# A change to a kernel

A Trainium2 kernel in raw Bass. Each change is traced through the code before it is run; then its result is given, and at the end why.

## The inputs

From the reference program:

~~~python
D_MODEL = 1024
BATCH = 1
SEQ = 512
DEPTH = 1
GRID_W = 64
CTX_LEN = 256
N_MOD = 6
DIFF_HEADS = 4
DIFF_DH = 64
DIFF_VD = 2 * DIFF_DH
ATTN_WIDTH = DIFF_HEADS * DIFF_VD
HY_WIDTH = D_MODEL - ATTN_WIDTH
HY_ORDER = 2
HY_DIRS = 2
HY_EMB_DIM = 33
HY_BANDS = (HY_EMB_DIM - 1) // 2
HY_FILTER_ORDER = 64
HY_DECAY_TARGET = 1e-2
HY_FAST_DECAY_PCT = 0.3
HY_SLOW_DECAY_PCT = 1.5
Q_COLS = DIFF_HEADS * 2 * DIFF_DH
K_COLS = Q_COLS
V_COLS = ATTN_WIDTH
HY_COLS = (HY_ORDER + 1) * HY_WIDTH
IN_COLS = Q_COLS + K_COLS + V_COLS + HY_COLS
MIX_WIDTH = ATTN_WIDTH + HY_WIDTH
D_FF = 2816
SHORT_CONV = 3
ROPE_BASE = 10000.0
QBLOCK = 128
EPS = 1e-6
F32 = jnp.float32
MEM_LEN = 256
MIX_WIDTH_2 = D_MODEL
HGRN_WIDTH = MIX_WIDTH_2 // 2
MLSTM_WIDTH = MIX_WIDTH_2 - HGRN_WIDTH
HGRN_HEADS = 4
HGRN_HEAD_DIM = HGRN_WIDTH // HGRN_HEADS
MLSTM_HEADS = 4
MLSTM_HEAD_DIM = MLSTM_WIDTH // MLSTM_HEADS
CONV_WIDTH = 5
XATTN_HEADS = 4
XATTN_HEAD_DIM = D_MODEL // XATTN_HEADS
CHUNK = 64
def setup_inputs(seed=0):
    out = dict(first_inputs(seed))
    for name, value in second_inputs(seed + 1).items():
        if name != "x":
            out[name + "_2"] = value
    return out
def setup_inputs(seed=0):
    import zlib
    import numpy as np
    out = dict(_drawn_inputs(seed))
    spreads = {}
    factors = {'norm_mix': 8.0,
     'norm_ffn': 8.0,
     'lam_q1': 8.0,
     'lam_k1': 8.0,
     'lam_q2': 3.715,
     'lam_k2': 24.747,
     'subln': 8.0,
     'hy_conv_b': 8.0,
     'hy_freq': 8.0,
     'hy_norm': 8.0,
     'ffn_conv_b': 8.0,
     'norm_xattn_2': 8.0,
     'norm_mem_2': 7.825,
     'hgrn_norm_2': 2.779,
     'mlstm_conv_b_2': 8.0,
     'mlstm_norm_2': 3.15,
     'norm_mlp_2': 6.518}
    for name, (base, spread) in spreads.items():
        noise = np.random.default_rng([zlib.crc32(name.encode()), seed]).standard_normal(out[name].shape)
        drawn = base * np.exp(spread * noise) if base else spread * noise
        out[name] = __import__('jax').numpy.asarray(drawn.astype(out[name].dtype))
    for name, factor in factors.items():
        out[name] = (out[name] * factor).astype(out[name].dtype)
    return out
~~~

## The kernel

This version passes the check below. Parts that the changes do not touch are left out, as marked.

~~~python
import math
from contextlib import ExitStack
import concourse.bass as bass
from concourse import mybir
import numpy as np
F32 = mybir.dt.float32
I32 = mybir.dt.int32
ALU = mybir.AluOpType
ACT = mybir.ActivationFunctionType
AX = mybir.AxisListType.X
P = 128
D = 1024
L = 512
# ... lines 14 to 16 left out
NT = L // P
HEADS = 4
# ... lines 19 to 80 left out
def job_plan():
# ... lines 82 to 133 left out
    for n, kind in enumerate(slabs2):
# ... lines 135 to 141 left out
        if n % 3 == 2:
            h = 2 * (n // 3)
            if last:
                j += [f"ho_{h}", f"ho_{h + 1}", f"{kind}_2", f"norm_ho_{h}", "acol", "br_0_f", "br_0_b", "gcol", f"{kind}_3", f"norm_ho_{h + 1}"]
            else:
                j += [f"ho_{h}", f"ho_{h + 1}", f"norm_ho_{h}", f"norm_ho_{h + 1}"]
    for h in range(-1, HEADS):
        if h >= 0:
            j += [f"num_{h}_f_{p}" for p in range(2)]
        if h + 1 < HEADS:
            j += [f"g_{h + 1}_{t}" for t in range(NT)]
# ... lines 153 to 192 left out
def slab_plan():
# ... lines 194 to 202 left out
    s += [(f"in2", n, f"{k}_3") for n, k in enumerate(["hq", "ff", "fb"] + PROJECTIONS)]
# ... lines 204 to 225 left out
def norm_plan():
# ... lines 227 to 232 left out
    out, at = {}, 0
    for name, k in n:
        out[name] = (at, k)
        at += 0 if name == "norm_mlp" else k
# ... lines 237 to 257 left out
def two_blocks(nc, io, out_dram):
# ... lines 259 to 267 left out
    with ExitStack() as ctx:
# ... lines 269 to 271 left out
        def sem(name):
            if name not in sems:
                sems[name] = ctx.enter_context(nc.semaphore(name))
            return sems[name]
# ... lines 276 to 280 left out
        arena = sb("arena", [P, TILES * 512 + GAP])
# ... lines 282 to 310 left out
        def tile(a):
            return arena[:, word_of(a):word_of(a) + 512]
# ... lines 313 to 370 left out
        hc_lo, hc_hi = (parts(n, a, 4).rearrange("p a c -> p (a c)").rearrange("p (k t) -> p k t", k=KD)
                        for n, a in (("hc_lo", 52), ("hc_hi", 78)))
        mix_lo, mix_hi = parts("mix_lo", 62, 8), parts("mix_hi", 46, 8)
        xn, xn_lo, xn_hi = tiles(48, 8), parts("xn_lo", 48, 8), parts("xn_hi", 58, 8)
        xq_in, xq_lo, xq_hi = tiles(70, 8), parts("xq_lo", 70, 8), parts("xq_hi", 48, 8)
        mlp_hi = parts("mlp_hi", 70, 8)
        ff_lo, ff_hi = parts("ff_lo", 16, FFH[0]), parts("ff_hi", 32, FFH[0])
        ffa = [tile(28 + n) for n in range(4)]
        hx = tiles(0, 8)
        hx_hi, hx_lo = parts("hx_hi", 62, 8), parts("hx2_lo", 0, 8)
        W_hi_in2 = [parts(f"weights_hi_in2_{a}", a, 8).rearrange("p a c -> p (a c)") for a in (46, 54)]
        q2, kf, kb, Fc, Gc = (words(a, 2048) for a in (8, 12, 16, 20, 24))
        lff, lfb = words(28, 2048), words(32, 2048)
        AB = [(words(28 + 4 * i, 1024), words(30 + 4 * i, 1024)) for i in range(2)]
        S = [words(36 + 5 * i, 2560) for i in range(2)]
        masks_f = words(40, len(LEVELS) * P).rearrange("p (n t) -> p n t", t=P)
        zbuf, ebuf = [tile(36), tile(37)], [tile(38), tile(39)]
        Vh = tiles(46, 4)
        mix2 = tiles(50, 8)
        mq, mk = tiles(58, 4), tiles(70, 4)
        VW = P + 1
        Vm = words(74, NT * HEADS * VW).rearrange("p (j h c) -> p j h c", j=NT, h=HEADS)
        mk_raw = tiles(54, 4)
        wgate = words(44, 1024).rearrange("p (k c) -> p k c", k=KD)
        wgate_hi, wgate_lo = (parts("wgate_" + n, a, 2).rearrange("p a c -> p (a c)").rearrange("p (k c) -> p k c", k=KD)
                              for n, a in (("hi", 82), ("lo", 44)))
        xg_hi = parts("xg_hi", 54, 8)
        xg_lo = [parts("xg_lo_26", 26, 6)[:, k, :] for k in range(6)] + [parts("xg_lo_14", 14, 2)[:, k, :] for k in range(2)]
        zg, reset = tile(80), tile(81)
        hrow, mrow = tile(82), tile(83)
        r_mid, r_mix = tile(24), tile(25)
        ho_buf = [tile(81), tile(82)]
        m_ig, m_e, m_lf, m_F, m_a, m_R, m_g = (tile(a) for a in (23, 8, 9, 13, 20, 21, 17))
        acol = tile(16)
        mD_b = [[tile(41)] + [tile(24 + n) for n in range(NT - 1, 0, -1)], [tile(62 + n) for n in range(NT)]]
        def mD(h, c):
            return mD_b[h % 2] if c == "b" else [tile(24 + n) for n in range(NT)]
        m_t, m_h = tile(29), [tile(28), tile(30)]
        m_diag = [tile(18), tile(19)]
        br_rows = [[tile(8 + 2 * h + d) for d in range(2)] for h in range(HEADS - 1)]
        limits = words(22, NT * 64).rearrange("p (t r) -> p t r", r=64)
        TILE_PAIRS = (((0, 1), (2, 3)), ((3, 2), (1, 0)))
        S2_f, S2_b = tiles(32, 4), [tiles(66, 4), tiles(36, 4)]
# ... lines 414 to 419 stand in the diff
                        for n, a in (("hm_lo", 20), ("hm_hi", 24)))
        vmem = words(32, 2 * D).rearrange("p (t e) -> p t e", t=2)
        qx = tiles(36, 8)
        xk_rows = words(58, 2 * D).rearrange("p (t e) -> p t e", t=2)
        pT = tiles(44, 2)
        pbuf = [tile(46), tile(47)]
        ao_lo, ao_hi = parts("ao_lo", 24, 8), parts("ao_hi", 16, 8)
        sq_lo, sq_hi = parts("sq_lo", 16, MH), parts("sq_hi", 32, MH)
        relu = [tile(a) for a in range(58, 62)]
        rsq = [tile(80), tile(81)]
        psum_full = sem("psum_full")
        psum_free = [sem(f"psum_free{b}") for b in range(8)]
        w_landed = [sem("w_landed0"), sem("w_landed1")]
        sq_ready, sq_used, sq_added = sem("sq_ready"), sem("sq_used"), sem("sq_added")
        rstd_ready, normed = sem("rstd_ready"), sem("normed")
        def full(eng, name):
            eng.wait_ge(psum_full, jobs[name] + 1)
            return PS[jobs[name] % 8]
        def done(eng, name):
            eng.wait_ge(psum_full, jobs[name] + 1)
        def free(ins, name):
            ins.then_inc(psum_free[jobs[name] % 8], 1)
        def evicted(eng, name):
            eng.wait_ge(psum_free[jobs[name] % 8], jobs[name] // 8 + 1)
        def conditions(s):
            return 2 if s < 4 else 1
        def loaded(eng, name, parts_=1):
            eng.wait_ge(sem("ld_" + name), 16 * parts_)
        w_hi, w_lo = sem("w_hi"), sem("w_lo")
        x_hi, x_lo = sem("x_hi"), sem("x_lo")
        def slab_halves(kind, n):
            words_ = FFH[n // 4] * 256 if kind == "down" else 4096
            s = slabs[kind, n][0] % 2
            return [(s, 0, words_ // 2), (s, words_ // 2, words_)]
        def landings(s):
            return 32 * sum(slab_list[t][:2] not in COLUMN_SLABS for t in range(s % 2, s + 1, 2))
        high_parts = {n: [parts(f"weights_hi_in2_{n}_{a}", a, 4) for a in homes] for n, homes in HIGH_HOMES.items()}
        def high_half(kind, n, i):
            if kind == "in2" and n in HIGH_HOMES:
                return high_parts[n][i].rearrange("p a c -> p (a c)")
            s, a, b = slab_halves(kind, n)[i]
            return high(kind, n)[:, a:b]
        def ring_columns(kind, n, m):
# ... lines 463 to 476 left out
        for name, (first, n) in norms.items():
            if name == "norm_mid":
                sq_list += [(pair, k, n) for k in range(n) for pair in ("norm_mid", "norm_mix2")]
            elif name not in ("norm_x", "norm_mix2"):
# ... lines 481 to 503 left out
        def _(sp):
# ... lines 505 to 525 left out
            def slab(kind, n, w, c0):
# ... lines 527 to 529 left out
                elif (kind, n) == ("mod", 2):
# ... lines 531 to 606 left out
            for h in range(1, HEADS):
                for d in range(2):
                    sp.dma_start(br_rows[h - 1][d], gate_rows[32 * d + h].partition_broadcast(P)).then_inc(sem(f"ld_br{h}{d}"), 16)
# ... lines 610 to 613 left out
            for t in range(NT):
                evicted(sp, f"g_{HEADS - 1}_{t}")
# ... lines 616 to 639 left out
        def _(pe):
# ... lines 641 to 704 left out
            def split_product(name, w, m, op, x2, width=L, order=range(KD)):
                ps = begin(name)
                c = slice(P * m, P * m + P)
                for n, k in enumerate(order):
# ... lines 709 to 712 left out
            def together(banks, wh, wl, x2, ready_hi, ready_lo, done_one, middle=None, at=KD, width=L, lows=0):
                for k in range(KD):
                    if k == at:
# ... lines 716 to 729 left out
            def first_products(kind, op, x2, width=L, middle=None, at=KD, lows=0):
                w = split_slab(kind, 0)
                hi, lo = (lambda k, m, w_=w_: w_[:, k, P * m:P * m + P] for w_ in w)
                together([open_bank(f"{kind}_{m}") for m in range(4)], hi, lo, x2,
                         lambda k: pe.wait_ge(x_hi, operand_no[op, k] + 1), lambda k: operand(op, k), end, middle, at, width, lows)
# ... lines 735 to 791 left out
            halves = [slice(64 * e, 64 * e + 64) for e in range(2)]
# ... lines 793 to 833 left out
            def token_product(name, t, op, hi, lo, w):
                ps = begin(name)
                c = slice(P * t, P * t + P)
# ... lines 837 to 853 left out
            for m in range(HEADS):
# ... lines 855 to 857 left out
                elif m % 2:
# ... lines 859 to 922 left out
            for o in range(2):
# ... lines 924 to 939 left out
                for m in range(HC):
                    for d, c in enumerate(("Zre", "Zim")):
                        ps = begin(f"{c}_{o}_{m}")
                        f = slice(512 * d + P * m, 512 * d + P * m + P)
# ... lines 944 to 968 left out
            first_products("out", "mix", (mix_hi, mix_lo), middle=lambda: norm_sum("norm_hy"), at=4, lows=4)
# ... lines 970 to 1019 left out
            cols = [slice(P * m, P * m + P) for m in range(HC)]
# ... lines 1021 to 1040 left out
            for n, kind in enumerate(["ff", "fb"]):
# ... lines 1042 to 1054 left out
            def level(hp, lev):
# ... lines 1056 to 1061 left out
                elif lev:
# ... lines 1063 to 1066 left out
                for e in range(2):
# ... lines 1068 to 1072 left out
                    if lev == 512:
# ... lines 1074 to 1080 left out
                        continue
# ... lines 1082 to 1086 left out
            def gate_columns():
                pe.wait_ge(sem("gate_a"), 2)
                ps = begin("acol")
# ... lines 1090 to 1092 left out
                for d, c in enumerate("fb"):
# ... lines 1094 to 1102 left out
            def projection(n, kind, m):
# ... lines 1104 to 1114 left out
                t = slice(P * m, P * m + P)
# ... lines 1116 to 1154 left out
            def state_output(h, d):
                c = "fb"[d]
                for p, pair in enumerate(TILE_PAIRS[d]):
                    ps = begin(f"num_{h}_{c}_{p}")
                    for i in pair:
                        sources = range(i + 1) if d == 0 else range(NT - 1, i - 1, -1)
                        out_ = ps[:, VW * (i % 2):VW * (i % 2) + VW]
                        for j in sources:
                            if d == 0:
                                pe.wait_ge(sem("S_ready"), NT * h + j + 1)
                            else:
                                evicted(pe, f"g_{h}_{j}")
# ... lines 1167 to 1174 left out
            for h in range(-1, HEADS):
                if h >= 0:
                    state_output(h, 0)
                if h + 1 < HEADS:
                    pe.wait_ge(sem("mqk_ready"), HC + h + 2)
                    for t in range(NT):
                        ps = begin(f"g_{h + 1}_{t}")
# ... lines 1182 to 1186 left out
            first_products("out2", "mix2", (mix2_hi, mix2_lo), middle=lambda: head_transposed(HEADS - 1), at=KD - 1, lows=KD - 1)
# ... lines 1188 to 1234 left out
            for n in range(XH * NT + 2):
# ... lines 1236 to 1247 left out
                for m, k0, k1 in XQ_PARTS.get(n, ()):
                    ps = begin(f"xq_{4 + m}") if k1 == KD else open_bank(f"xq_{4 + m}")
                    c = slice(P * m, P * m + P)
# ... lines 1251 to 1255 left out
                for m, k0, k1 in XO_PARTS.get(n, ()):
                    w = split_half("xo", 0)
                    ps = begin(f"out3a_{m}") if k1 == KD // 2 else open_bank(f"out3a_{m}")
                    c = slice(P * m, P * m + P)
# ... lines 1260 to 1292 left out
            def mlp_part(first, q):
                for n in range(4):
# ... lines 1295 to 1298 left out
                    if n == 0:
# ... lines 1300 to 1305 left out
                        continue
                    xh, xl = (mlp_hi, xn_lo) if n == 1 else (sq_hi, sq_lo)
                    for m, j in enumerate(js):
                        c = slice(P * m, P * m + P)
# ... lines 1310 to 1322 left out
        def _(act):
            A = nc.scalar.activation
            def copy(out, name, src):
                full(act, name)
                free(A(out, src, ACT.Copy), name)
# ... lines 1328 to 1346 left out
            def split_x(dst, src, bias=None):
                f = ACT.Copy if bias is None else ACT.Identity
                A(dst, src, f, **({} if bias is None else {"bias": bias})).then_inc(x_hi, 1)
            def square_tile(name, k, src, width=L, scale=None):
                i = sq_at[name, k]
                if i >= 2:
# ... lines 1353 to 1355 left out
                    elif pname not in norm_acc:
                        act.wait_ge(sq_used, sq_count[i - 2])
                    elif pk:
# ... lines 1359 to 1361 left out
            def norm_squares(name, src, width=L, before=None):
                at = norm_names.index(name)
                if at and name in norm_acc:
                    done(act, norm_names[at - 1])
# ... lines 1366 to 1369 left out
            def norm_factor(name, width=L, features=D):
# ... lines 1371 to 1374 left out
                free(A(rstd[:, 0:width], ps[:, 0:width], ACT.Ln, scale=1.0 / features, bias=eps[:]), name)
                evicted(act, name)
                A(rstd[:, 0:width], rstd[:, 0:width], ACT.Exp, scale=-0.5).then_inc(rstd_ready, 1)
# ... lines 1378 to 1400 left out
            def decays(o):
                for i in range(8 * o, 8 * o + 8):
                    if i == 2:
                        full(act, "x_parts")
                        free(A(x_parts, PS[jobs["x_parts"] % 8][:], ACT.Copy, scale=1.0 / 32), "x_parts")
# ... lines 1406 to 1412 left out
                    A(dec[i % 2], delta[:, 512 * (2 * o + d):512 * (2 * o + d) + 512], ACT.Exp,
# ... lines 1414 to 1422 left out
            A(lam[:, 0:2], lam[:, 0:2], ACT.Exp).then_inc(sem("lam_exp"), 1)
# ... lines 1424 to 1440 left out
            def heads_out(c, n):
                for m in range(HEADS):
# ... lines 1443 to 1445 left out
                    free(A(raw[:, m, :], ps[:], ACT.Copy), f"{c}_{m}")
# ... lines 1447 to 1457 left out
            def hyena_mid(m):
                ps = full(act, f"hy_{m}")
                A(u[:, m, :], ps[:], ACT.Identity, scale=pc("hy_conv_w", 12 + m), bias=pc("hy_conv_b", m)).then_inc(sem("hy_mid"), 1)
# ... lines 1461 to 1468 left out
            def attention_exp(n):
# ... lines 1470 to 1474 left out
                for m in (1, 0):
# ... lines 1476 to 1479 left out
                    for e in range(2):
                        name = f"s_{h}_{t}_{m}_{e}"
                        ps = full(act, name)
                        A(abuf[n % 2][:, m, 384 * e:384 * e + 384], ps[:, 0:384], ACT.Exp, bias=st[:, 6 + m:7 + m],
# ... lines 1484 to 1547 left out
            def gelu_tiles(half, i, u_, following):
# ... lines 1549 to 1556 left out
                elif following:
                    split_w(*following)
                for n in (2 * u_, 2 * u_ + 1):
# ... lines 1560 to 1568 left out
                    A(f, PS[ja % 8][:], ACT.Identity, scale=w("ffn_conv_w", FK), bias=w("ffn_conv_b", 0)).then_inc(sem("ff_mid"), 1)
# ... lines 1570 to 1606 left out
            free(A(r_mid, ps[:], ACT.Ln, scale=1.0 / D, bias=eps[:]), "norm_mid")
            evicted(act, "norm_mid")
            A(r_mid, r_mid, ACT.Exp, scale=-0.5).then_inc(sem("mid_ready"), 1)
            evicted(act, "norm_mix2")
            A(r_mix, r_mix, ACT.Ln, scale=1.0 / D, bias=eps[:]).then_inc(sem("mix2_log"), 1)
            act.wait_ge(sem("mix2_log"), 1)
            A(r_mix, r_mix, ACT.Exp, scale=-0.5).then_inc(sem("mix2_ready"), 1)
# ... lines 1614 to 1618 left out
            A(zg, zg, ACT.Identity, bias=pc("gate_b"))
            for m in range(HC):
                evicted(act, f"hq_{m}")
                q = q2[:, 512 * m:512 * m + 512]
                A(q, q, ACT.Silu, bias=pc("b_in_2", m))
            log_exp_tables()
            steps = hgrn_steps()
            def own_keys(hp):
# ... lines 1627 to 1630 left out
                c = slice(1024 * hp, 1024 * hp + 1024)
                for dst, src in zip(AB[0], (kf, kb)):
                    A(dst, src[:, c], ACT.Exp).then_inc(sem("own_keys"), 1)
            for d, kind in enumerate(("ff", "fb")):
                for m in range(HC):
# ... lines 1636 to 1639 left out
                    A(zbuf[n % 2], ps[:], ACT.Identity, bias=pc("b_in_2", 4 + n)).then_inc(sem("z_ready"), 1)
                    A(ebuf[n % 2], ps[:], ACT.Abs, bias=pc("b_in_2", 4 + n)).then_inc(psum_free[jobs[f"{kind}_{m}"] % 8], 1)
                    evicted(act, f"{kind}_{m}")
                    A(ebuf[n % 2], ebuf[n % 2], ACT.Exp, scale=-1.0).then_inc(sem("fe"), 1)
                    act.wait_ge(sem("fe"), 2 * n + 1)
                    A(ebuf[n % 2], ebuf[n % 2], ACT.Ln, bias=1.0).then_inc(sem("fe"), 1)
# ... lines 1646 to 1652 left out
            def far_out(h):
# ... lines 1654 to 1660 left out
                free(A(s[:, :, 512:640], pv[:, 1], ACT.Copy), name)
                for g in range(2):
# ... lines 1663 to 1665 left out
                    free(A(sv[:, 2 * g:2 * g + 2, 256 * (1 - g):256 * (1 - g) + 256], ps[:].rearrange("p (j t) -> p j t", j=2),
                           ACT.Copy), name)
            def far_exp(hp, lev, dst, left, right, dl, dr):
                o, l, r = (v.rearrange("p (h j t) -> p h j t", h=2, j=NT)
                           for v in (dst, left[:, 1024 * hp:1024 * hp + 1024], right[:, 1024 * hp:1024 * hp + 1024]))
                def from_ref(h, j, row):
                    c = 4 * (2 * hp + h) + j
                    return A(o[:, h, j, :], l[:, h, j, :], ACT.Exp, scale=-1.0, bias=refs[:, row, c:c + 1])
                if lev == 256:
# ... lines 1675 to 1677 left out
                    return A(o[:, :, 1:4:2, :], r[:, :, 1:4:2, :], ACT.Exp)
# ... lines 1679 to 1681 left out
                A(o[:, :, 2, :], r[:, :, 2, :], ACT.Exp)
                for h in range(2):
                    c = 4 * (2 * hp + h) + 2
                    ins = A(o[:, h, 3, :], r[:, h, 3, :], ACT.Exp, bias=refs[:, dr, c:c + 1])
                return ins
            def decay_exp(hp, lev):
# ... lines 1688 to 1700 left out
                elif lev:
                    act.wait_ge(sem("EA_ready"), near_count(hp, lev))
                    A(A_, A_, ACT.Exp).then_inc(sem("decay_A"), 1)
                    act.wait_ge(sem("EB_ready"), near_count(hp, lev))
                    A(B_, B_, ACT.Exp).then_inc(sem("decay_B"), 1)
# ... lines 1706 to 1708 left out
            def projection_out(n, kind, m):
# ... lines 1710 to 1713 left out
                if kind in ("hg", "mo"):
                    if kind == "mo":
                        act.wait_ge(sem("conv_done"), HC + m + 1)
                    free(A(mix2[:, m + 4 * (kind == "mo"), :], ps[:], ACT.Identity, bias=b), f"{kind}_{m}")
                else:
                    raw_ = mk if kind == "mq" else mk_raw
                    free(A(raw_[:, m, :], ps[:], ACT.Identity, bias=b), f"{kind}_{m}")
                if kind in ("mq", "mk"):
# ... lines 1722 to 1725 left out
                    A(o[:, m, :], raw_[:, m, :], ACT.Identity, scale=pc("mlstm_conv_w_2", 16 + c0 + m),
                      bias=pc("mlstm_conv_b_2", c0 + m)).then_inc(sem("conv_mid"), 1)
# ... lines 1728 to 1731 left out
            def forget_logs():
# ... lines 1733 to 1737 left out
                A(m_e[0:64, :], m_e[0:64, :], ACT.Exp, scale=-1.0).then_inc(sem("g_act"), 1)
                act.wait_ge(sem("g_act"), 4)
                A(m_e[0:64, :], m_e[0:64, :], ACT.Ln, bias=1.0).then_inc(sem("g_act"), 1)
            for n, kind in enumerate(PROJECTIONS):
# ... lines 1742 to 1753 left out
                        projection_out(n, kind, m)
                    for n_, i in SPLIT_AT.get((n, m), ()):
                        if n_ < RING:
                            split_w("in2", n_, (i,))
                        else:
                            split_columns(n_, i)
                    if levels and levels[-1][1] == 512:
                        for e in range(2):
                            far_out(2 * levels[-1][0] + e)
                        if levels[-1][0] == 0:
                            own_keys(1)
                if kind == "hg":
                    for m in range(HC):
                        evicted(act, f"hg_{m}")
                        A(mix2[:, m, :], mix2[:, m, :], ACT.Silu).then_inc(sem("gate_ready"), 1)
                    log_exp_tables()
                if n % 3 == 2:
                    hp = n // 3
                    for h in (2 * hp, 2 * hp + 1):
                        if h == 3:
                            act.wait_ge(sem("gate_m"), 1)
                            A(m_g[0:64, :], m_g[0:64, :], ACT.Exp, scale=-1.0).then_inc(sem("gate_g"), 1)
                        if hp:
                            act.wait_ge(sem("ho_gated"), h - 1)
                        copy(ho_buf[h % 2], f"ho_{h}", PS[jobs[f"ho_{h}"] % 8][:])
                        evicted(act, f"ho_{h}")
                        norm_squares(f"norm_ho_{h}", lambda k: ho_buf[h % 2])
                    if hp == 0:
                        for h in range(2):
                            norm_factor(f"norm_ho_{h}", features=P)
            for n, kind in ((2, "mq"), (3, "mk")):
                for m in range(HC):
                    conv_silu(n, kind, m)
            log_exp_tables()
            projection_out(5, "mo", 2)
            norm_factor("norm_ho_2", features=P)
            ps = full(act, "acol")
            free(A(acol[:, 0:256], ps[:, 0:256], ACT.Copy), "acol")
            evicted(act, "acol")
            A(acol[:, 256:512], acol[:, 0:256], ACT.Copy, scale=-1.0).then_inc(sem("acol_minus"), 1)
            def decay(h, d, c):
                if h == 0:
                    name = f"br_{h}_{c}"
                    ps = full(act, name)
# ... lines 1798 to 1804 stand in the diff
                        for j in range(NT):
                            evicted(act, f"g_{h - 2}_{j}")
# ... lines 1807 to 1812 stand in the diff
                    A(m_diag[d][:, P * n:P * n + P], ps[:, b], ACT.Relu, scale=-1.0, bias=acol[:, c0:c0 + 1]).then_inc(sem("D_relu"), 1)
# ... lines 1814 to 1824 stand in the diff
                    done(act, f"ht_{h - 2}")
                for p, pair in enumerate(TILE_PAIRS[0]):
                    ps = full(act, f"num_{h}_f_{p}")
                    act.wait_ge(sem("den_inverse"), 2 * h + p + 1)
                    for i in pair:
                        ins = A(m_h[h % 2][:, P * i:P * i + P], ps[:, VW * (i % 2):VW * (i % 2) + P], ACT.Copy, scale=stat[:, h % 2, i:i + 1])
                    free(ins, f"num_{h}_f_{p}")
            def head_factor(h):
                for p in range(2):
                    evicted(act, f"num_{h}_b_{p}")
                st = stat[:, h % 2, :]
                for i in range(NT):
                    ins = A(m_t[:, P * i:P * i + P], m_h[h % 2][:, P * i:P * i + P], ACT.Square, accum_out=st[:, 8 + i:9 + i])
                ins.then_inc(sem("mo_squared"), 1)
                act.wait_ge(sem("mo_squared"), h + 1)
                A(st[:, 8:12], st[:, 8:12], ACT.Ln, scale=1.0 / P, bias=eps[:]).then_inc(sem("mo_log"), 1)
                act.wait_ge(sem("mo_log"), h + 1)
                A(st[:, 12:16], st[:, 8:12], ACT.Exp, scale=-0.5).then_inc(sem("mo_factor"), 1)
            for d, c in enumerate("fb"):
                decay(0, d, c)
            projection_out(5, "mo", 3)
            norm_factor("norm_ho_3", features=P)
            decay(1, 0, "f")
            decay(1, 1, "b")
            def output_gates():
                for m in range(HC):
                    evicted(act, f"mo_{m}")
                    A(mix2[:, 4 + m, :], mix2[:, 4 + m, :], ACT.Sigmoid).then_inc(sem("gate_ready"), 1)
                log_exp_tables()
            def lstm_high(h):
                evicted(act, f"ht_{h}")
                split_x(mix2_hi[:, HC + h, :], mix2[:, HC + h, :])
            for h in range(HEADS):
                forward_scaled(h)
                if h == 1:
                    output_gates()
                if h + 2 < HEADS:
                    decay(h + 2, 0, "f")
                    decay(h + 2, 1, "b")
                elif h + 2 == HEADS:
                    split_w("out2", 0)
                head_factor(h)
                if h + 2 == HEADS:
                    act.wait_ge(sem("ho_gated"), HEADS)
# ... lines 1869 to 1910 left out
            for n in range(XH * NT + 3):
                if n < XH * NT:
# ... lines 1913 to 1918 left out
                    A(pbuf[n % 2][:, 0:MEM], ps[:, 0:MEM], ACT.Exp, bias=stat[:, n % 2, 1:2], scale=XD ** -0.5,
# ... lines 1920 to 1962 left out
        def _(dve):
# ... lines 1964 to 2002 left out
            def sine_argument(n):
                ps = full(dve, f"h{n + 1}")
                free(V.tensor_scalar(sin_u[:, 0:256], ps[:, 0:256], hy_par[:, n:n + 1], fq, ALU.add, ALU.mult), f"h{n + 1}")
# ... lines 2006 to 2013 left out
            def spectrum_pair(o, c, m):
# ... lines 2015 to 2022 left out
                free(V.tensor_tensor(k[:, m, :], k[:, m, :], ps[:], ALU.add), name)
            def mod_column(s):
                ps = full(dve, f"modc_{s}")
                b = pc("b_mod", 4 * s, 4).unsqueeze(2).to_broadcast([P, 4, 1])
                free(V.tensor_tensor(mod[:, 4 * s:4 * s + 4, 0:1], ps[:, 0:8].rearrange("p (m c) -> p m c", c=2)[:, :, 0:1], b, ALU.add), f"modc_{s}")
            def first_mod_columns():
# ... lines 2029 to 2035 left out
                free(ins, "modc_0")
                dve.wait_ge(sem("mod_columns"), 3)
                evicted(dve, "modc_0")
            def mod_products(s, rows_):
                acc = mod_acc[s % 2]
                for k in rows_:
                    i = KD * (s - SUMMED_MODS[0]) + k
                    dve.wait_ge(sem(f"ld_mod_row{i % 4}"), 16 * (i // 4 + 1))
                    row = mod_ring[i % 4]
                    g = silu[:, k, 6:7]
                    if k == 0:
                        done(dve, f"modc_{s - 2 if s >= 6 else 0}")
                        V.tensor_scalar(acc, row, g, None, ALU.mult).then_inc(sem("mod_added"), 1)
                    else:
                        dve.wait_ge(sem("mod_added"), i)
                        ins = V.scalar_tensor_tensor(acc, row, g, acc, ALU.mult, ALU.add)
# ... lines 2052 to 2082 left out
            free(V.tensor_tensor(mod_row[0], mod_row[0], ps[:], ALU.add), "mods_1")
# ... lines 2084 to 2138 left out
            def hyena_taps(m):
# ... lines 2140 to 2143 left out
                free(V.scalar_tensor_tensor(u[:, m, 0:L - 1], ps[:, 1:L], w[1], u[:, m, 0:L - 1], ALU.mult, ALU.add), f"hy_{m}")
# ... lines 2145 to 2208 left out
            for o in range(2):
                if o:
                    done(dve, "y_0_3")
                for t in range(NT):
# ... lines 2213 to 2216 left out
                    free(V.tensor_tensor(zt_lo[t // 2][:, t % 2, :], ps[:], zt_hi[:, t, :].bitcast(F32), ALU.subtract), f"zt_{o}_{t}")
                for m in range(HC):
# ... lines 2219 to 2224 left out
                    free(V.tensor_tensor(Y[:, 4 + m, :], zr[:], Kim[o][:, m, :], ALU.mult), re)
                    zi = full(dve, im)
                    V.tensor_tensor(ta, zi[:], Kim[o][:, m, :], ALU.mult).then_inc(sem("spec"), 1)
                    free(V.tensor_tensor(tb, zi[:], Kre[o][:, m, :], ALU.mult), im)
# ... lines 2229 to 2241 left out
                for c in range(HC):
# ... lines 2243 to 2249 left out
                    free(V.tensor_tensor(left, left, ps[:, 256:512], ALU.subtract), name)
# ... lines 2251 to 2261 left out
            for m in range(KD):
# ... lines 2263 to 2265 left out
                free(V.scalar_tensor_tensor(x[:, m, :], ps[:], mod[:, 16 + m, 0:1], x[:, m, :], ALU.mult, ALU.add), f"out_{m}")
# ... lines 2267 to 2309 left out
            def half_out(kind, half, gain, after):
                for m in range(KD):
# ... lines 2312 to 2316 left out
                    free(V.scalar_tensor_tensor(x[:, m, :], ps[:], g, x[:, m, :], ALU.mult, ALU.add), f"{kind}_{n}")
# ... lines 2318 to 2346 left out
            free(V.tensor_tensor(r_mix, r_mix, r_mid, ALU.mult), "norm_mix2")
# ... lines 2348 to 2355 left out
            for name, dst in [("gates", zg)] + [(f"hq_{m}", q2[:, 512 * m:512 * m + 512]) for m in range(HC)]:
                ps = full(dve, name)
                free(V.tensor_tensor(dst, ps[:], rstd[:], ALU.mult), name)
            dve.wait_ge(normed, sum(norms["norm_mix2"]))
            def own_keys(hp):
                c = slice(1024 * hp, 1024 * hp + 1024)
# ... lines 2362 to 2368 left out
            for d, (lf, kk, C) in enumerate(((lff, kf, Fc), (lfb, kb, Gc))):
                for m in range(HC):
                    n = HC * d + m
                    c = slice(512 * m, 512 * m + 512)
# ... lines 2373 to 2400 left out
            def split(a, hp, lev, own=True):
                v = a[:, 1024 * hp:1024 * hp + 1024] if own else a
# ... lines 2403 to 2432 left out
            def near_out(hp, lev):
                for e in range(2):
# ... lines 2435 to 2439 left out
                    if lev == 0:
                        if hp:
                            done(dve, f"ho_{h - 2}")
                        free(V.tensor_copy(o, d_), name)
                    else:
# ... lines 2445 to 2447 left out
                        free(V.copy_predicated(o, mk_, d_), name)
            groups = [[(hp, lev)] for hp in range(2) for lev in [0] + LEVELS]
            groups = groups[:8] + [[(0, 256), (0, 512)]] + groups[8:] + [[(1, 256), (1, 512)]]
            def projection_out(kind, m):
                if kind in ("hi", "mv"):
                    ps = full(dve, f"{kind}_{m}")
                    if kind == "hi":
                        free(V.tensor_tensor(Vh[:, m, :], ps[:], hrow, ALU.add), f"{kind}_{m}")
# ... lines 2456 to 2459 left out
                    free(V.tensor_tensor(Vm[:, m, :, 0:P], *heads, ALU.add), f"{kind}_{m}")
# ... lines 2461 to 2479 left out
            def splits_behind(n, m):
                at = HC * n + m - 1
                for n_, i in SPLIT_AT.get(divmod(at, HC), ()):
# ... lines 2483 to 2515 left out
                        if following and following != (1, 512):
                            queries_decayed(*following)
                        pending.append(step)
                    if not levels:
                        splits_behind(n, m)
                    if (n, m) == SECOND_HEADS:
                        queries_decayed(1, LEVELS[0])
                    projection_out(kind, m)
                    if (n, m) in CONV_AT:
                        scores_out()
                        for tap in CONV_AT[n, m]:
                            convolution(*tap)
                scores_out()
                if n == 2:
                    for h in range(2):
                        head_normed(h)
                if n == 3:
                    for h in range(2):
                        head_gated(h)
            dve.wait_ge(sem("g_act"), 5)
            link(V.scalar_tensor_tensor(m_lf[0:64, :], m_lf[0:64, :], 0.0, m_e[0:64, :], ALU.min, ALU.subtract))
            one = ones[:, 0:1]
            done(dve, "lv_3_512_1")
            def scans(out, src, op):
                for d in range(2):
                    r = slice(32 * d, 32 * d + 32)
                    o, s_ = out[r, :], src[r, :]
                    if d:
                        o, s_ = o[:, ::-1], s_[:, ::-1]
                    link(V.tensor_tensor_scan(o, one[r, :].to_broadcast([32, L]), s_, 0.0, ALU.mult, op))
            scans(m_F, m_lf, ALU.add)
            V.tensor_tensor(m_a[0:64, :], m_ig[0:64, :], m_F[0:64, :], ALU.subtract).then_inc(sem("gate_a"), 1)
            dve.wait_ge(sem("gate_a"), 1)
            scans(m_R, m_a, ALU.max)
            V.tensor_tensor(m_g[0:64, :], m_F[0:64, :], m_R[0:64, :], ALU.add).then_inc(sem("gate_m"), 1)
            V.tensor_scalar(m_R[0:64, :], m_R[0:64, :], -1.0, None, ALU.mult).then_inc(sem("gate_a"), 1)
            for m in (2, 3):
                convolution("mk", m)
            head_normed(2)
            head_gated(2)
            for t in range(NT):
                evicted(dve, f"mv_{t}")
            def head_scores(h, d, c):
                if h > d:
# ... lines 2560 to 2566 stand in the diff
                        dve.wait_ge(sem("D_far"), (3 * (2 * h + d) - 4 if h else 2 * d) + n + 1)
                    g = full(dve, f"g_{h}_{j}")
                    ins = V.scalar_tensor_tensor(S2(h, d)[:, j, lo:hi], g[:, lo:hi], float(P) ** -0.5, mD(h, c)[n][:, lo:hi],
                                                 ALU.mult, ALU.mult)
                    if d == 0:
                        ins.then_inc(sem("S_ready"), 1)
                    else:
                        if n == 0:
                            dve.wait_ge(sem("S_ready"), NT * (h + 1))
                        free(ins, f"g_{h}_{j}")
            def head_limit(h, d, p):
                name = f"num_{h}_{'fb'[d]}_{p}"
                ps = full(dve, name)
                i0 = min(TILE_PAIRS[d][p])
                den, inv = ps[:, P:2 * VW:VW], stat[:, h % 2, 4 * d + i0:4 * d + i0 + 2]
                link(V.scalar_tensor_tensor(inv, den, -1.0, limits[:, i0:i0 + 2, 32 * d + h], ALU.mult, ALU.max))
                link(V.tensor_tensor(inv, den, inv, ALU.max))
                return V.reciprocal(inv, inv)
            def forward_limits(h):
                for p in range(2):
                    head_limit(h, 0, p).then_inc(sem("den_inverse"), 1)
            def directions_added(h):
                for p, pair in enumerate(TILE_PAIRS[1]):
                    link(head_limit(h, 1, p))
                    name = f"num_{h}_b_{p}"
                    ps = PS[jobs[name] % 8]
                    evicted(dve, f"num_{h}_f_{1 - p}")
                    for i in pair:
                        r_ = m_h[h % 2][:, P * i:P * i + P]
                        ins = V.scalar_tensor_tensor(r_, ps[:, VW * (i % 2):VW * (i % 2) + P], stat[:, h % 2, 4 + i:5 + i], r_, ALU.mult, ALU.add)
                    free(ins, name)
            def head_scaled(h):
                dve.wait_ge(sem("mo_factor"), h + 1)
                r_ = m_h[h % 2].rearrange("p (i c) -> p i c", i=NT)
                V.tensor_tensor(r_, r_, stat[:, h % 2, 12:16].unsqueeze(2).to_broadcast([P, NT, P]), ALU.mult).then_inc(sem("mh_ready"), 1)
            def lstm_out(h):
                ps = full(dve, f"ht_{h}")
                dve.wait_ge(sem("gate_ready"), HC + h + 1)
                g = mix2[:, HC + h, :]
                free(V.scalar_tensor_tensor(g, ps[:], pc("mlstm_norm_2", h), g, ALU.mult, ALU.mult), f"ht_{h}")
            def lstm_low(h):
                k = HC + h
                split_x("mix2", k, mix2_lo[:, k, :], mix2[:, k, :], mix2_hi[:, k, :])
            ps = full(dve, "gcol")
            free(V.tensor_copy(limits, ps[:, 0:64 * NT].rearrange("p (t r) -> p t r", r=64)), "gcol")
            evicted(dve, "gcol")
            for d, c in enumerate("fb"):
                head_scores(0, d, c)
            head_normed(3)
            head_gated(3)
            for h in range(HEADS):
                forward_limits(h)
                if h + 1 < HEADS:
                    for d, c in enumerate("fb"):
# ... lines 2621 to 2636 left out
            def residual(kind, tiles_):
                for m in tiles_:
                    ps = full(dve, f"{kind}_{m}")
                    free(V.tensor_tensor(xb[:, m, :], ps[:], xb[:, m, :], ALU.add), f"{kind}_{m}")
# ... lines 2641 to 2661 left out
            def heads_low(h):
                for e in range(2):
# ... lines 2664 to 2666 left out
                    free(V.tensor_tensor(ao_lo[:, k, :], ps[:], ao_hi[:, k, :].bitcast(F32), ALU.subtract), f"xo_{h}_{e}")
# ... lines 2668 to 2744 left out
        def _(pool):
            G = nc.gpsimd
            G.memset(eps[:], EPS)
            G.memset(ones[:], 1.0).then_inc(sem("ones_ready"), 1)
            def load(dst, src, name):
                pool.dma_start(dst, src).then_inc(sem("ld_" + name), 16)
            def add_square(name, k, width=L):
# ... lines 2752 to 2756 left out
                G.tensor_tensor(acc, acc, sq[i % 2][:, 0:width], ALU.add).then_inc(sq_added, 1)
# ... lines 2758 to 2764 left out
                s += SUMMED_MODS[0]
                if i >= 4:
                    pool.wait_ge(sem("mod_added"), i - 3)
                pool.dma_start(mod_ring[i % 4], io["w_mod"][P * k:P * k + P, 512 * s:512 * s + 512]).then_inc(sem(f"ld_mod_row{i % 4}"), 16)
            done(pool, f"hy_{3 * HC - 1}")
            load(Zdft, tables["dft_z"].rearrange("(t p) f -> p t f", p=P), "dft_z")
            done(pool, f"wt_{HEADS - 1}_{NT - 1}_1")
            load(Zdft_lo, tables["dft_z_lo"].rearrange("(t p) f -> p t f", p=P), "dft_z_lo")
            def spectrum_sums(o):
                for m in range(HC - 1):
                    ta, tb = hyt[m % 2]
                    pool.wait_ge(sem("spec"), 2 * (HC * o + m + 1))
                    G.tensor_tensor(Y[:, m, :], Y[:, m, :], ta, ALU.subtract).then_inc(sem("y_added"), 1)
                    evicted(pool, f"Zre_{o}_{m}")
                    evicted(pool, f"Zim_{o}_{m}")
                    G.tensor_tensor(Y[:, 4 + m, :], Y[:, 4 + m, :], tb, ALU.add).then_inc(sem("y_added"), 1)
            spectrum_sums(0)
            spectrum_sums(1)
            def split_half(kind, n, e):
                s, a, b = slab_halves(kind, n)[e]
                pool.wait_ge(w_hi, 2 * split_no[kind, n] + e + 1)
                G.tensor_tensor(W_lo[:, s, a:b], W[:, s, a:b], W_hi[:, s, a:b].bitcast(F32), ALU.subtract).then_inc(w_lo, 1)
            for e in range(2):
                split_half("out", 0, e)
            done(pool, "y_1_3")
            load(x, io["xT"].rearrange("(k p) t -> p k t", p=P), "x2")
            add_squares("norm_hy")
            add_squares("norm_ffn")
            for m in range(KD):
                done(pool, f"out_{m}")
            G.memset(wgate, 0.0).then_inc(sem("wgate_zero"), 1)
            pool.wait_ge(sem("wgate_zero"), 1)
            for g in range(4):
                with nc.allow_non_contiguous_dma("four gate columns"):
                    pool.dma_start(wgate[:, :, 32 * g:32 * g + 4], io["w_in_2"][:, 4608 + 4 * g:4612 + 4 * g].rearrange(
                        "(k p) c -> p k c", p=P)).then_inc(sem("ld_wgate"), 16)
            for k in range(1, KD):
                for name in ("norm_mid", "norm_mix2"):
                    add_square(name, k)
            done(pool, "ff_3")
            load(masks_f, io["masks"].rearrange("p (n t) -> p n t", t=P), "masks")
            done(pool, "fb_3")
            load(tiles(82, 2), io["bias_rows"].partition_broadcast(P).rearrange("p (a t) -> p a t", a=2), "bias_rows")
# ... lines 2808 to 2825 stand in the diff
            add_squares("norm_mem", MEM)
            for name in ("norm_xa", "norm_mlp", "norm_fin"):
                add_squares(name)
def columns(v):
    v = np.asarray(v, np.float32).reshape(-1)
    return v.reshape(-1, P).T
def shape_constants():
    f32 = np.float32
    con = np.zeros((P, NCON), f32)
    con[:, slice(*CCOL["ident"])] = np.eye(P)
    p = np.arange(P)
    partner = np.where(p % 32 < 16, p + 16, p - 16)
    swap = np.zeros((P, P), f32)
    swap[partner, p] = 1
    con[:, slice(*CCOL["swap"])] = swap
    s, t = np.meshgrid(p, p, indexing="ij")
    tri = np.concatenate([s <= t, s >= t], axis=1).astype(f32)
    times = np.linspace(0.0, 1.0, L, dtype=f32)
    con[:, slice(*CCOL["neg_t"])] = -times.reshape(NT, P).T
    masks = np.zeros((P, len(LEVELS), P), f32)
    for n, b in enumerate(LEVELS):
        masks[:, n] = (s // b == t // b) & ((s % b < b // 2) != (t % b < b // 2))
    tok = np.arange(L)
    inv = f32(10000.0) ** (-np.arange(16, dtype=f32) / f32(16))
    pos = np.where((p % 64 < 32)[:, None], tok // 64, tok % 64).astype(f32)
    ang = (pos * inv[p % 16][:, None]).astype(f32).astype(np.float64)
    sign = np.where(p % 32 < 16, -1.0, 1.0)[:, None]
    rope = np.concatenate([np.cos(ang), sign * np.sin(ang)]).astype(f32)
    bands = 16
    w = (f32(2.0 * math.pi) * np.arange(L, dtype=f32)[:, None] / f32(L)).astype(f32)
    f = np.linspace(1e-4, bands - 1, bands, dtype=f32)[None, :]
    fw = (f * w).astype(f32).astype(np.float64)
    z = np.concatenate([times[:, None], np.cos(fw), -np.sin(fw)], axis=1).astype(f32)
    fast, slow = math.log(1e-2) / 0.3, math.log(1e-2) / 1.5
    delta = np.abs(np.linspace(fast, slow, 4 * HW, dtype=f32))
    k = np.arange(L)
    arg = 2 * math.pi * (np.outer(k, k) % (2 * L)) / (2 * L)
    nyq = np.where(k % 2, -1.0, 1.0)
    im = -np.sin(arg)
    im[:, 0] = nyq
    dft = np.concatenate([np.cos(arg), im], axis=1).astype(f32)
    weight = np.where(k == 0, 1.0, 2.0)[:, None] / (2 * L)
    ire, iim = weight * np.cos(arg), -weight * np.sin(arg)
    iim[0] = nyq / (2 * L)
    idft = np.concatenate([ire, iim]).astype(f32)
    return {"consts": con, "tri": tri, "masks": masks.reshape(P, -1), "rope": rope, "pos": np.ascontiguousarray(z.T), "delta": delta,
# ... lines 2872 to 2878 left out
        lo, hi = PCOL[name]
# ... lines 2880 to 2889 left out
    lo = PCOL["gate_b"][0]
# ... lines 2891 to 2912 left out
~~~

## The check

Each version is built for the chip and then run in the instruction-level simulator with its race detector on. The run must end, and the outputs must be finite and agree with the reference within bounds. A version can fail by a data race, a semaphore race, a deadlock, NaN or inf, wrong values, a read of memory that it has not written, or a refusal by the build. The simulator fills memory that was never written with NaN and refuses most reads of bytes that still belong to an earlier tile.

## Change 1, to the kernel above

~~~diff
--- before.py
+++ after.py
@@ -414,6 +414,7 @@
         def S2(h, d):
             return S2_b[h % 2] if d else S2_f
         tri = words(40, 2 * P).rearrange("p (d t) -> p d t", d=2)
+        ceiling = tile(40)[:, 2 * P:4 * P].rearrange("p (d t) -> p d t", d=2)
         mix2_lo, mix2_hi = parts("mix2_lo", 50, 8), parts("mix2_hi", 42, 8)
         memT, hm, kmem = (words(a, KD * MEM).rearrange("p (k t) -> p k t", k=KD) for a in (16, 20, 28))
         hm_lo, hm_hi = (parts(n, a, 4).rearrange("p a c -> p (a c)").rearrange("p (k t) -> p k t", k=KD)
@@ -1798,7 +1799,6 @@
                 else:
                     act.wait_ge(sem(f"ld_br{h}{d}"), 16)
                     ps = br_rows[h - 1][d]
-                    act.wait_ge(sem("D_masked"), 8 * (h - 1) + 4 * d + 4)
                     if d == 0:
                         act.wait_ge(sem("S_ready"), NT * h)
                     elif h >= 2:
@@ -1807,6 +1807,16 @@
                 row = 32 * d + h
                 order = range(NT) if d == 0 else range(NT - 1, -1, -1)
                 act.wait_ge(sem("acol_minus"), 1)
+                if h:
+                    for n, j in enumerate(order):
+                        own = slice(P * j, P * j + P)
+                        bias = acol[:, 64 * j + row:64 * j + row + 1]
+                        act.wait_ge(sem("br_masked"), 8 * (h - 1) + 4 * d + n + 1)
+                        A(mD(h, c)[n][:, own], m_diag[d][:, P * n:P * n + P], ACT.Exp, bias=bias).then_inc(sem("D_own"), 1)
+                        if n < NT - 1:
+                            lo, hi = (P * j + P, L) if d == 0 else (0, P * j)
+                            A(mD(h, c)[n][:, lo:hi], ps[:, lo:hi], ACT.Exp, bias=bias).then_inc(sem("D_far"), 1)
+                    return
                 for n, j in enumerate(order):
                     b = slice(P * j, P * j + P)
                     c0 = 256 + 64 * j + row
@@ -1814,11 +1824,10 @@
                 for n, j in enumerate(order[:-1]):
                     lo, hi = (P * j + P, L) if d == 0 else (0, P * j)
                     ins = A(mD(h, c)[n][:, lo:hi], ps[:, lo:hi], ACT.Exp, bias=acol[:, 64 * j + row:64 * j + row + 1])
-                    if n < 2 or h:
+                    if n < 2:
                         ins.then_inc(sem("D_far"), 1)
-                if h == 0:
-                    free(ins, name)
-                act.wait_ge(sem("D_relu"), 4 * (2 * h + d + 1))
+                free(ins, name)
+                act.wait_ge(sem("D_relu"), 4 * (d + 1))
                 A(m_diag[d], m_diag[d], ACT.Exp, scale=-1.0).then_inc(sem("D_diag"), 1)
             def forward_scaled(h):
                 if h >= 2:
@@ -2560,7 +2569,10 @@
                     done(dve, f"num_{h - 1 - d}_{c}_1")
                 for n, j in enumerate(range(NT) if d == 0 else range(NT - 1, -1, -1)):
                     lo, hi = (P * j, L) if d == 0 else (0, P * j + P)
-                    dve.wait_ge(sem("D_masked"), 8 * h + 4 * d + n + 1)
+                    if h:
+                        dve.wait_ge(sem("D_own"), 8 * (h - 1) + 4 * d + n + 1)
+                    else:
+                        dve.wait_ge(sem("D_masked"), 4 * d + n + 1)
                     if h == 0 and n == 2:
                         evicted(dve, f"br_{h}_{c}")
                     elif n < 3:
@@ -2808,18 +2820,25 @@
             done(pool, "ho_3")
             load(tri, io["tri"].rearrange("p (d t) -> p d t", d=2), "tri")
             loaded(pool, "tri")
+            G.tensor_scalar(ceiling, tri, 1e30, -1e30, ALU.mult, ALU.add).then_inc(sem("ceiling"), 1)
+            pool.wait_ge(sem("ceiling"), 1)
             for h in range(HEADS):
                 for d in range(2):
                     for n, j in enumerate(range(NT) if d == 0 else range(NT - 1, -1, -1)):
+                        own, at = slice(P * j, P * j + P), slice(P * n, P * n + P)
+                        if h == 0:
+                            if n == 0:
+                                pool.wait_ge(sem("D_diag"), d + 1)
+                            G.tensor_tensor(mD(0, "fb"[d])[n][:, own], m_diag[d][:, at], tri[:, d, :], ALU.mult).then_inc(sem("D_masked"), 1)
+                            continue
                         if n == 0:
-                            pool.wait_ge(sem("D_diag"), 2 * h + d + 1)
-                        if d == 0 and h:
-                            pool.wait_ge(sem("S_ready"), NT * h)
-                        elif d and h >= 2:
-                            evicted(pool, f"g_{h - 2}_{j}")
-                        G.tensor_tensor(mD(h, "fb"[d])[n][:, P * j:P * j + P], m_diag[d][:, P * n:P * n + P], tri[:, d, :],
-                                        ALU.mult).then_inc(sem("D_masked"), 1)
-            pool.wait_ge(sem("D_masked"), 8 * HEADS)
+                            pool.wait_ge(sem(f"ld_br{h}{d}"), 16)
+                        if h == 1:
+                            pool.wait_ge(sem("D_masked"), 4 * d + n + 1)
+                        else:
+                            pool.wait_ge(sem("D_own"), 8 * (h - 2) + 4 * d + n + 1)
+                        G.tensor_tensor(m_diag[d][:, at], br_rows[h - 1][d][:, own], ceiling[:, d, :], ALU.add).then_inc(sem("br_masked"), 1)
+            pool.wait_ge(sem("D_own"), 8 * (HEADS - 1))
             done(pool, "gcol")
             load(memT, io["memT"].rearrange("(k p) t -> p k t", p=P), "mem")
             split_half("out2", 0, 0)
~~~

### Trace

1. The diff, hunk by hunk.
 - Hunk 1 adds `ceiling`, words 256 to 511 of tile 40, after `tri` (words 0 to 255).
 - Hunk 2 removes the ACT wait on `D_masked` in `decay` for h >= 1.
 - Hunk 3 adds a branch for h >= 1. It waits on `br_masked`, writes the own block of `mD(h, c)[n]` by Exp (`D_own`), then the far block (`D_far`), then returns.
 - Hunk 4 leaves the old relu path for h = 0 only; `D_far` is raised there for n < 2.
 - Hunk 5 makes DVE's `head_scores` wait on `D_own` for h >= 1 in place of `D_masked`.
 - Hunk 6 has Pool build `ceiling`, mask head 0 as before, and for h >= 1 write `br + ceiling` into `m_diag` (`br_masked`). The `memT` load now waits on `D_own` 24.

2. Does `ceiling` overlap live data? `S[0] = words(36, 2560)` is five tiles, 36 to 40, and `masks_f` also starts at 40. Pool loads `tri` after `done(pool, "ho_3")`, and `ho_2`/`ho_3` are the last products that take these states. The even backward D uses tile 41 and `S2_b[1]` uses 36 to 39, so the half tile is separate from both. No overlap appears. The operands are SBUF only, so the rule against GpSimd touching PSUM is kept.

3. Are the values right? tri = 1 gives 1e30 - 1e30 = 0 and tri = 0 gives -1e30. Adding a row of -R leaves the row, or -1e30. `Exp` with bias a then gives exp(a - R), or 0. In the kept triangle R is the running maximum of a from `scans(m_R, m_a, ALU.max)`, so a - R <= 0 and the old clamp had nothing to do there. The values hold, and nothing turns infinite.

4. Is `m_diag` reused safely? Head 0 is read by Pool with `D_masked` 1 to 8. At h = 1 Pool waits `4 * d + n + 1`: 1 for (d 0, n 0), 8 for (d 1, n 3), which is exactly the read of that slice. At h = 2 it waits `D_own` `4 * d + n + 1`, and at h = 3 it waits 8 more, which is ACT's read for the preceding head. ACT runs heads 1, 2, 3, forward then backward, so the total is 24. `pool.wait_ge(sem("D_own"), 24)` therefore covers the last use of `m_diag` before `memT` lands on tiles 16 to 19. The reuse is ordered.

5. Is there a cycle? Pool's head 1 needs the `ld_br` loads and head 0's masks, which need `D_diag` 1 and 2 from `decay(0, ...)`, and those precede `decay(1, ...)`. Head 2 on Pool needs head 1's `D_own`, which ACT raises before it asks for head 2. No cycle follows from the printed lines.

6. Are the own blocks of mD free when ACT writes them? For d = 0 ACT waits `S_ready` `NT * h`, the previous head's forward reads. For d = 1 and h >= 2 it waits the eviction of every `g_{h - 2}_j`, raised by DVE's backward read. The even backward tiles 27, 26 and 25 use columns below 384, 256 and 128, while the forward blocks there start at 384, 256 and 128. Head 1's tiles 62 to 65 come after `projection_out(5, "mo", 3)` waited for the last product. These writes are covered.

7. Does DVE wait for the far blocks? It reads `mD(h, c)[n][:, lo:hi]`; for h = 1, d = 0, n = 0 that is columns 0 to 511: own 0 to 127 and far 128 to 511. Its waits are `D_own` 1 and the unchanged `dve.wait_ge(sem("D_far"), (3 * (2 * h + d) - 4 if h else 2 * d) + n + 1)`. The value is 3*2 - 4 + 0 + 1 = 3.

8. What has `D_far` reached by then? Head 0 raises it for n = 0 and 1 in each direction, 4 in all. Head 1's forward far blocks are therefore counts 5, 6, 7. DVE waits 3, 4, 5 for n = 0, 1, 2. The first two are met by head 0 alone, and 5 shows only the far block of n = 0. The base is two short.

9. That disagrees with a constant of the passing code, so the old order must have come from elsewhere. Before the change ACT issued all far Exps, then waited `D_relu` and issued the Exp that raised `D_diag`; Pool waited on `D_diag` and then raised `D_masked`, and DVE waited on `D_masked`. ScalarE's queue is strict FIFO in the Trainium skill, and the kernel leans on that order: head 0's final far Exp alone carries `free`. So `D_masked` brought every far block with it, and the low `D_far` target never mattered.

10. Does `D_own` bring the far block? In the new branch, for each n, ACT issues own n (`D_own`), then far n (`D_far`). `D_own` n + 1 shows own n and, by FIFO, far n - 1. Far n comes after it. At n = 0 nothing DVE waits for follows ACT's far write; the same is true at n = 1 and n = 2. At n = 3 there is no far block.

11. Could another wait order it? `full(dve, "g_1_0")` is a PE completion. Between head 0 and head 1, DVE runs `head_normed(3)`, `head_gated(3)` and `forward_limits(0)`; the first pair depends on `norm_factor("norm_ho_3")`, which ACT issues before `decay(1, 0, "f")`. `forward_limits(0)` needs num products of head 0, whose inputs are head 0's scores. The `for d, c` loop's call itself is left out, but every printed line of `head_scores` is seen. Nothing later than the far write on ACT is waited for.

12. The backward direction repeats it: d = 1, n = 0 waits 3*3 - 4 + 1 = 6, while its far block is count 8. Heads 2 and 3 keep the shortfall of two: for h = 2, d = 0, n = 0 the wait is 9 and the far block is count 11.

13. Weighing. Tile 24, columns 128 to 511, is written by ACT for head 1 and read by DVE with no order between them. The read can take head 0's decay on some schedules, but those bytes were written and finite, so the unordered pair itself is met first by the race detector. `D_far` is raised by ACT alone in a fixed order, so no semaphore race stands beside it. The forecast is a data race on the far blocks of `mD`.

Verdict before the run: it fails with a data race (chance of passing: 4 in 100).

### Result

The version failed with a data race.

~~~text
RaceCondition: Single-core race (core 0)
READ(arena) without proper synchronization with prior op WRITE(arena) which is Activation instruction #649, but this READ is only synchronized with Activation instructions through #648.
Prior Instruction I-9128 : ACT Activation out=[dt.float32@arena_set+12416:[[43024, 128], [1, 384]]] in=[dt.float32@arena_set+4224:[[43024, 128], [1, 384]], dt.float32@arena_set+8193:[[43024, 128], [1, 1]], 1, 0] func=ActivationFunctionType.Exp  update:S[D_far]++1
Current Instruction I-12073 : DVE TensorScalarPtr wait:S[psum_full]>=391 out=[dt.float32@arena_set+16384:[[43024, 128], [1, 512]]] in=[dt.float32@bank6_set:[[512, 128], [1, 512]], 0.08838834764831845, dt.float32@arena_set+12288:[[43024, 128], [1, 512]]] op0=AluOpType.mult reverse0=False op1=AluOpType.mult reverse1=False apply_transpose=False is_tensor_scalar_addr=False is_scalar_tensor_tensor=True is_tensor_tensor_scan=False negate_second_output=False  update:S[S_ready]++1
~~~

## Trying a fix

Steps 7 to 10 found this. Activation #649 is head 1's far Exp into tile 24 (12416 = 24 * 512 + 128); DVE's wait on `D_own` 1 reaches only #648. The base in the `D_far` wait, two short for every later head, must be `3 * (2 * h + d) - 2`.

~~~diff
--- before.py
+++ after.py
@@ -2577,5 +2577,5 @@
                         evicted(dve, f"br_{h}_{c}")
                     elif n < 3:
-                        dve.wait_ge(sem("D_far"), (3 * (2 * h + d) - 4 if h else 2 * d) + n + 1)
+                        dve.wait_ge(sem("D_far"), (3 * (2 * h + d) - 2 if h else 2 * d) + n + 1)
                     g = full(dve, f"g_{h}_{j}")
                     ins = V.scalar_tensor_tensor(S2(h, d)[:, j, lo:hi], g[:, lo:hi], float(P) ** -0.5, mD(h, c)[n][:, lo:hi],
~~~

Head 0 raises `D_far` four times and each later direction three times, so head 1 forward now waits for 5, 6, 7 and backward for 8, 9, 10. Head 3 backward ends at 22, exactly the total, so no wait is unreachable. ACT raises each count without needing that same read. What remains is a hidden fault behind the first race, such as a left-out line that leaned on the old `D_masked` order; the printed reuses look ordered. Chance of passing: 88 in 100.

The patched version passed the check.

The run confirms that the corrected base orders the far blocks and that no fault shows behind the race in the simulator; the patched version was not run on a chip. The patch cures the fault: each target is now the count of the far block that DVE reads, so it adds no more order than needed and gives up no part of the change. The one line serves heads 1 to 3 in both directions, so the printed code shows no other place to mend.

## Why change 1 failed

The deciding rule comes from the code's counts: a wait for a count proves only the increments up to it, so a target two short proves nothing of the block about to be read. The Trainium skill's overview adds that engines synchronize only through semaphores.

The short constant stood in the passing kernel. There ACT issued the far Exps before the `D_diag` Exp, and Pool's `D_masked`, awaited by DVE, followed it. A chip would be exposed too: DVE could multiply by head 0's old decay (not run).

The trace in hindsight. The forecast before the first run was right. Steps 7 to 10 decided it and hold, and step 12 recounts correctly. Steps 2 and 11 rested on left-out lines (the last users of `S[0]`, the bodies of `head_normed` and `head_gated`). The result settles step 11's doubt: no other wait ordered the reported pair. The pass of the patched version settles, for the simulator, the doubts about `ceiling`, `m_diag` reuse and a cycle.

To carry over. When a change replaces the semaphore a consumer waits on, recount every neighbouring wait whose target may have been too low but was covered by the old chain, and check which writes the new semaphore's increments actually follow on the producing engine.
